# A change to a kernel

A Trainium2 kernel in Tile. Each change is traced through the code before it is run; then its result is given, and at the end why.

## The inputs

From the reference program:

~~~python
D_MODEL = 1024
BATCH = 1
SEQ = 1024
DEPTH = 2
N_A_LAYERS = DEPTH // 2
N_B_LAYERS = DEPTH - N_A_LAYERS
CONV_WIDTH = 31
FOX_HEADS = 16
FOX_HEAD_DIM = D_MODEL // FOX_HEADS
MEM_LEN = 256
MEM_HEADS = 4
MEM_HEAD_DIM = D_MODEL // MEM_HEADS
D_FF = 4 * D_MODEL
Q_BLOCK = 128
RMS_EPS = 1e-6
LN_EPS = 1e-5
kernel_name = "yoco_conformer_fox_hybrid"
_drawn_inputs = setup_inputs
def setup_inputs(seed: int = 0) -> dict:
    key = jax.random.key(seed)
    ks = iter(jax.random.split(key, 40))
    def nrm(shape, scale):
        return jax.random.normal(next(ks), shape, jnp.float32) * scale
    def gain(shape):
        return 1.0 + nrm(shape, 0.05)
    D = D_MODEL
    return {
        "x": nrm((BATCH, SEQ, D), 1.0),
        "mem": nrm((BATCH, MEM_LEN, D), 1.0),
        "norm_mix_g": gain((DEPTH, D)),
        "norm_mem_g": gain((DEPTH, D)),
        "norm_memsrc_g": gain((DEPTH, D)),
        "norm_ff_g": gain((DEPTH, D)),
        "mem_wq": nrm((DEPTH, D, D), D ** -0.5),
        "mem_wk": nrm((DEPTH, D, D), D ** -0.5),
        "mem_wv": nrm((DEPTH, D, D), D ** -0.5),
        "mem_wo": nrm((DEPTH, D, D), 0.5 * D ** -0.5),
        "ff_w1": nrm((DEPTH, D, D_FF), D ** -0.5),
        "ff_w2": nrm((DEPTH, D_FF, D), 0.5 * D_FF ** -0.5),
        "conv_pw1_w": nrm((N_A_LAYERS, D, 2 * D), D ** -0.5),
        "conv_pw1_b": nrm((N_A_LAYERS, 2 * D), 0.02),
        "conv_dw_w": nrm((N_A_LAYERS, CONV_WIDTH, D), CONV_WIDTH ** -0.5),
        "conv_dw_b": nrm((N_A_LAYERS, D), 0.02),
        "conv_ln_g": gain((N_A_LAYERS, D)),
        "conv_ln_b": nrm((N_A_LAYERS, D), 0.02),
        "conv_pw2_w": nrm((N_A_LAYERS, D, D), 0.5 * D ** -0.5),
        "conv_pw2_b": nrm((N_A_LAYERS, D), 0.02),
        "kv_norm_g": gain((D,)),
        "kvf_w": nrm((D, 2 * D + FOX_HEADS), D ** -0.5),
        "fgate_b": 3.0 + nrm((FOX_HEADS,), 0.5),
        "fox_wq": nrm((N_B_LAYERS, D, D), D ** -0.5),
        "fox_wo": nrm((N_B_LAYERS, D, D), 0.5 * D ** -0.5),
        "final_norm_g": gain((D,)),
    }
def setup_inputs(seed=0):
    import zlib
    import numpy as np
    out = dict(_drawn_inputs(seed))
    spreads = {}
    factors = {'norm_mix_g': 3.057,
     'norm_mem_g': 8.0,
     'norm_memsrc_g': 8.0,
     'conv_pw1_b': 7.631,
     'conv_dw_b': 4.435,
     'conv_ln_g': 3.036,
     'conv_ln_b': 8.0,
     'kv_norm_g': 6.351}
    for name, (base, spread) in spreads.items():
        noise = np.random.default_rng([zlib.crc32(name.encode()), seed]).standard_normal(out[name].shape)
        drawn = base * np.exp(spread * noise) if base else spread * noise
        out[name] = __import__('jax').numpy.asarray(drawn.astype(out[name].dtype))
    for name, factor in factors.items():
        out[name] = (out[name] * factor).astype(out[name].dtype)
    return out
~~~

## The kernel

This version passes the check below. Parts that the changes do not touch are left out, as marked.

~~~python
import math
from contextlib import ExitStack, contextmanager
from functools import partial
from collections import defaultdict
from itertools import chain
import concourse.bass as bass
import concourse.tile as tile
from concourse import mybir
from concourse._compat import with_exitstack
from concourse.masks import make_causal_mask, make_identity
F32 = mybir.dt.float32
F32R = mybir.dt.float32r
AF = mybir.ActivationFunctionType
ALU = mybir.AluOpType
AX = mybir.AxisListType
PSUM = bass.MemoryType.PSUM
P = 128
D = 1024
S = 1024
NCH = D // P
HALF = 512
MEM = 256
MEM_HEADS = 4
FF = 4096
FFC = 1024
HEADS = 16
HD = 64
TAPS = 31
PAD = TAPS - 1
SMALL_FIRST = 4000
# ... lines 31 to 42 stand in the diff
COLS = {}
_n = 0
for _name, _w in (
    ("mix0", 8), ("mix1", 8), ("mem0", 8), ("mem1", 8), ("src0", 8), ("src1", 8),
    ("ff0", 8), ("ff1", 8), ("kv", 8), ("final", 8),
    ("pw1_b", 16), ("dw_b", 8), ("ln_g", 8), ("ln_b", 8), ("pw2_b", 8), ("dw_w", 8 * TAPS),
):
    COLS[_name] = _n
    _n += _w
NCOLS = _n
class Halves:
    def __init__(self, pool):
        self.tiles = [
            [pool.tile([P, HALF], F32, name=f"x{c}{t}") for t in range(2)] for c in range(NCH)
        ]
    def __getitem__(self, index):
        _, c, sl = index
        t = sl.start // HALF
        return self.tiles[c][t][:, sl.start - t * HALF : sl.stop - t * HALF]
@with_exitstack
def trunk(ctx, tc, a, out):
    nc = tc.nc
    act, dve, pool, pe = nc.scalar, nc.vector, nc.gpsimd, nc.tensor
    const = ctx.enter_context(tc.tile_pool(name="const", bufs=1))
    wp = ctx.enter_context(tc.tile_pool(name="w", bufs=2))
    dram = ctx.enter_context(tc.tile_pool(name="dram", bufs=1, space=bass.MemoryType.DRAM))
# ... lines 69 to 81 left out
    def in_order():
        traced = nc.cur_bb.bb.instructions
        last = traced[-1]
        yield
        start = next(k for k in reversed(range(len(traced))) if traced[k] is last) + 1
        before = {}
        for i in traced[start:]:
            if i.engine in before:
                tc.add_manual_dep(
                    i, before[i.engine],
                    mybir.DependencyInfo(mybir.DependencyClass.NoSync, mybir.DependencyReason.DATA),
                    reason="in order",
                )
            before[i.engine] = i.name
    xpool = ExitStack()
# ... lines 97 to 99 left out
    def load_x(x, src, sl):
        for c in range(NCH):
            nc.sync.dma_start(x[:, c, sl], src[:, c, sl])
    X = open_x()
    hpool = None
    nrm = ctx.enter_context(tc.tile_pool(name="nrm", bufs=2))
    shift(nrm)
    ps = ctx.enter_context(tc.tile_pool(name="ps", bufs=2, space=PSUM))
    def bank(p):
        return p.tile([P, HALF], F32, name="mm", tag="mm")
    def banks(n):
        return tc.tile_pool(name="pm", bufs=n, space=PSUM)
    def split(hi, lo, src, sub=None):
        act.copy(hi, src)
        (sub or dve).tensor_tensor(lo, src, hi.bitcast(F32), op=ALU.subtract)
    def token_mean(acc):
        m = bank(ps)[:, : acc.shape[-1] // P]
# ... lines 117 to 119 left out
    def spread(v):
        nb = v.shape[-1]
        r = bank(ps)
        with tc.high_priority(offset=SMALL_FIRST):
# ... lines 124 to 129 left out
    def sum_of_squares(chunks):
        n = chunks[0].shape[-1]
        acc = nrm.tile([P, HALF], F32, name="acc", tag="t", bufs=4)[:, :n]
        for c, ch in enumerate(chunks):
            if c == 0:
                act.activation(acc, ch, AF.Square)
            else:
                sq = nrm.tile([P, HALF], F32, name="t", tag="t", bufs=4)[:, :n]
                act.activation(sq, ch, AF.Square)
                dve.tensor_tensor(acc, acc, sq, op=ALU.add)
        return acc
    def inverse_rms(chunks, eps):
        acc = sum_of_squares(chunks)
        with tc.high_priority(offset=SMALL_FIRST):
            return rms_of_sums(acc, eps)
    def rms_of_sums(acc, eps):
        m = token_mean(acc)
        nb = m.shape[-1]
        v = nrm.tile([P, 4], F32, name="v")[:, :nb]
        dve.tensor_scalar(v, m, eps, None, op0=ALU.add)
        r = nrm.tile([P, 4], F32, name="r")[:, :nb]
        pool.tensor_tensor(r, v, mhalf[:, :nb], op=ALU.pow)
        return r
    def by_coming(sl):
        return [X[:, c, sl] for c in ((0, 1, 4, 5, 2, 3, 6, 7) if sl.start == 0 else (0, 1, 4, 5, 6, 7, 2, 3))]
    def rmsnorm_split(tiles, chunks, gain=None, coming=None):
        rb = spread(inverse_rms(coming or chunks, RMS_EPS))
        n = chunks[0].shape[-1]
        for c, ch in enumerate(chunks):
            t = nrm.tile([P, HALF], F32, name="h", tag="t", bufs=4)[:, :n]
            if gain:
                dve.scalar_tensor_tensor(t, ch, col(gain, c), rb, op0=ALU.mult, op1=ALU.mult)
            else:
                dve.tensor_tensor(t, ch, rb, op=ALU.mult)
            split(*tiles[c], t)
    @contextmanager
    def operand_pool():
        nonlocal hpool
        with tc.tile_pool(name="h", bufs=1, reuse_waits="tile") as hpool:
# ... lines 169 to 171 left out
    def normalize(hs, gain, sl):
        rmsnorm_split(
            [[y[:, sl] for y in h] for h in hs], [X[:, c, sl] for c in range(NCH)], gain, by_coming(sl)
        )
    def normalized(gain=None):
        hs = operands()
        for sl in HALVES:
            normalize(hs, gain, sl)
        return hs
    def weights(src, gain=None):
        n = src.shape[-1]
        raw = wp.tile([P, NCH, P], F32, name="raw", tag="raw", bufs=2)[:, :, :n]
        nc.sync.dma_start(raw, src)
# ... lines 185 to 187 left out
        wh = wp.tile([P, NCH, P], F32R, name="wh", tag="wh")[:, :, :n]
        wl = wp.tile([P, NCH, P], F32R, name="wl", tag="wl")[:, :, :n]
        split(wh, wl, raw)
        return wh, wl
    def passes(a, b):
        return ((a[0], b[0]),) if len(a) == 1 else ((a[1], b[0]), (a[0], b[1]), (a[0], b[0]))
    def product(out_ps, terms):
        terms = [p for t in terms for p in passes(*t)]
        for i, (x, y) in enumerate(terms):
            pe.matmul(out_ps, x, y, start=i == 0, stop=i == len(terms) - 1)
# ... lines 198 to 201 left out
    def linear(pm, get, n, hs, evac, sls=HALVES):
        for m in range(n):
            w = get(m)
            for sl in sls:
                t = bank(pm)
                product(t, by_weights(w, hs, sl))
                evac(m, sl, t)
    def linear_by_halves(pm, get, n, hs, evac):
        for sl in HALVES:
            linear(pm, get, n, hs, evac, (sl,))
    def add_to_x(m, sl, t):
        dve.tensor_tensor(X[:, m, sl], t, X[:, m, sl], op=ALU.add)
    def conv_layer(pm, prep):
        with tc.tile_pool(name="conv", bufs=2) as cp:
            for sl in HALVES:
                next(prep)
                load_x(X, a["xT"], sl)
# ... lines 219 to 223 left out
            def layer_norm(s, acc):
                nm = nrm.tile([P, 4], F32, name="nm")
# ... lines 226 to 228 left out
                C = [X[:, m, HALVES[s]] for m in range(NCH)]
                for c in C:
                    dve.tensor_tensor(c, c, nmb, op=ALU.add)
                rb = spread(inverse_rms(C, LN_EPS))
                for m, c in enumerate(C):
                    dve.tensor_tensor(c, c, rb, op=ALU.mult)
                    act.activation(c, c, AF.Silu, bias=col("ln_b", m), scale=col("ln_g", m))
                    split(*(y.rearrange("p (n s) -> p s n", s=2)[:, s, :] for y in ss[m]), c)
            def add_x(m, sl, t):
                x = nrm.tile([P, HALF], F32, name="x", tag="t", bufs=4)
                nc.sync.dma_start(x, a["xT"][:, m, sl])
                dve.scalar_tensor_tensor(
                    X[:, m, sl], t, col("pw2_b", m), x, op0=ALU.add, op1=ALU.add
# ... lines 242 to 273 left out
    def gated_unit(pm, cp, m, ws, hs, u, sl):
        sg = cp.tile([P, HALF], F32, name="sg")
        for j, w in zip((1, 0), ws):
# ... lines 277 to 280 left out
            else:
                dve.scalar_tensor_tensor(
                    u[:, :, sl.start // 2 : sl.stop // 2],
                    t.rearrange("p (n s) -> p s n", s=2), col("pw1_b", m),
                    sg.rearrange("p (n s) -> p s n", s=2), op0=ALU.add, op1=ALU.mult,
                )
    def tap_sums(cp):
        n = TAPS // 2
        w = par[:, COLS["dw_w"] : COLS["dw_w"] + NCH * TAPS].rearrange("p (m t) -> p m t", m=NCH)
        sums = cp.tile([P, NCH, n + 1], F32, name="sums", bufs=1)
        dve.tensor_copy(sums[:, :, n : n + 1], w[:, :, 2 * n :])
        two = w[:, :, : 2 * n].rearrange("p m (t s) -> p m t s", s=2)
        dve.tensor_tensor(sums[:, :, :n], two[:, :, :, 0], two[:, :, :, 1], op=ALU.add)
        return sums
    def convolve(cp, m, u, sums):
# ... lines 296 to 299 left out
        dve.tensor_tensor(d0, even[:, : n + k], odd[:, : n + k], op=ALU.subtract)
        dve.tensor_tensor(d1, even[:, 1 : n + k], odd[:, : n + k - 1], op=ALU.subtract)
        both = cp.tile([P, n], F32, name="both")
        dve.tensor_scalar(
            both, odd[:, :n], sums[:, 0:1], col("dw_b", m), op0=ALU.mult, op1=ALU.add
        )
        for j in range(1, k + 1):
            dve.scalar_tensor_tensor(
                both, odd[:, j : j + n], sums[:, j : j + 1], both, op0=ALU.mult, op1=ALU.add
            )
        out = [X[:, m, sl] for sl in HALVES]
        for s, d, taps in ((0, d0, k + 1), (1, d1, k)):
            y = both
            for j in range(taps):
                w = col("dw_w", m * TAPS + 2 * j + s)
                dve.scalar_tensor_tensor(
                    out[s], d[:, j : j + n], w, y, op0=ALU.mult, op1=ALU.add
                )
                y = out[s]
    mats = [
        (
            dram.tile([P, NCH, D], F32, name=f"mqk{layer}"),
            dram.tile([NCH, P, NCH, P], F32, name=f"mvo{layer}"),
        )
        for layer in range(2)
# ... lines 325 to 327 left out
    def prep_pools(n):
        with tc.tile_pool(name="prep", bufs=2) as pp, tc.tile_pool(name="pps", bufs=n, space=PSUM) as pq:
            yield pp, pq
    def memory_matrices(pp, pq, layer):
        wq, wk, wv, wo = (a[f"mem_{n}{layer}"] for n in ("wq", "wk", "wv", "wo"))
        ad, vd = mats[layer]
        def get(src):
            raw = pp.tile([P, NCH, P], F32, name="praw", bufs=3)
            nc.sync.dma_start(raw, src)
            return raw
        mem = pp.tile([P, NCH, MEM], F32, name="mem", bufs=1)
        nc.sync.dma_start(mem, a["memT"])
        if layer == 0:
            r = inverse_rms([mem[:, c, :] for c in range(NCH)], RMS_EPS)
# ... lines 342 to 344 left out
        for c in range(NCH):
            act.activation(mem[:, c, :], mem[:, c, :], AF.Copy, scale=col(f"src{layer}", c))
        for h in range(MEM_HEADS):
            kv = []
            for w, n in ((wk, "kt"), (wv, "vt")):
                t = bank(pq).rearrange("p (c m) -> p c m", c=2)
                for c in range(2):
                    x = get(w[2 * h + c])
                    product(t[:, c, :], [((x[:, k, :],), (mem[:, k, :],)) for k in range(NCH)])
                o = pp.tile([P, 2, MEM], F32, name=n, bufs=1)
                if w is wk:
                    if layer == h == 0:
                        dve.tensor_copy(rt, r)
                        dve.tensor_copy(rs, spread(r))
                    rb = mem_r[1].unsqueeze(1).to_broadcast([P, 2, MEM])
                    with tc.high_priority(offset=SMALL_FIRST):
                        dve.tensor_tensor(o, t, rb, op=ALU.mult)
                else:
                    act.copy(o, t)
# ... lines 364 to 366 left out
            for j in range(2):
                x = get(wq[h, j])
                for g in range(2):
                    t = bank(pq).rearrange("p (f m) -> p f m", f=2)
                    o = pp.tile([P, 4, P], F32, name="o").rearrange("p (f b) n -> p f (b n)", f=2)
                    for f in range(2):
# ... lines 373 to 375 left out
                        gain = col(f"mem{layer}", 4 * j + 2 * g + f)
# ... lines 377 to 381 left out
            for j in range(2):
                x = get(wo[h, j])
                for mc in range(2):
                    t = bank(pq)
# ... lines 386 to 401 left out
    def mem_attention(layer):
        ad, vd = mats[layer]
        with (
            operand_pool(),
            banks(4) as pm,
            tc.tile_pool(name="mps", bufs=2, space=PSUM) as pq,
            tc.tile_pool(name="mp", bufs=1) as pp,
            tc.tile_pool(name="mt", bufs=2) as tp,
        ):
            A = operands()
            for c in range(NCH):
                raw = wp.tile([P, NCH, P], F32, name="raw", tag="raw", bufs=2)
                nc.sync.dma_start(raw.rearrange("p k n -> p (k n)"), ad[:, c, :])
                split(*A[c], raw.rearrange("p k n -> p (k n)"))
            def scores(xs, sc, blk):
                scale = sc[:, blk : blk + 1]
                for g in range(2):
                    s = bank(pm)
                    product(s, [
                        (
                            [x[:, blk * P : (blk + 1) * P] for x in xs[k]],
                            [y[:, g * HALF : (g + 1) * HALF] for y in A[k]],
# ... lines 424 to 426 left out
                    p = tp.tile([P, HALF], F32, name="p", bufs=3)
                    mx = tp.tile([P, 2], F32, name="mx")
                    dve.reduce_max(mx, s.rearrange("p (h m) -> p h m", h=2), axis=AX.X)
# ... lines 430 to 442 left out
            def transposed(pt, blk, g, p):
                t = bank(pq)
                for i in range(4):
                    pe.transpose(t[:, i * P : (i + 1) * P], p[:, i * P : (i + 1) * P], ident)
                split(
# ... lines 448 to 450 left out
            late = None
            for sl in HALVES:
                sc = tp.tile([P, 16], F32, name="sc")[:, :4]
                r = inverse_rms([X[:, c, sl] for c in range(NCH)], RMS_EPS)
                dve.tensor_scalar(sc, r, 1.0 / math.sqrt(D // MEM_HEADS), None, op0=ALU.mult)
                pt = [pp.tile([P, NCH, HALF], F32R, name=f"pt{x}") for x in "hl"]
                probs = [[x[:, k, :] for x in pt] for k in range(NCH)]
                xs = [[pp.tile([P, HALF], F32R, name=f"xs{x}{c}") for x in "hl"] for c in range(NCH)]
                for c in range(NCH):
                    split(*xs[c], X[:, c, sl])
                for blk in range(4):
                    for g, p in scores(xs, sc, blk):
                        if late:
                            transposed(*late)
                        late = pt, blk, g, p
                early = [(weights(vd[m]), bank(pm)) for m in range(2)]
                half = HALF // 2
                for w, t in early:
                    product(t[:, :half], by_weights(w, probs, slice(0, half)))
                transposed(*late)
                late = None
                for m in range(NCH):
                    w, t = early[m] if m < len(early) else (weights(vd[m]), bank(pq))
                    rest = slice(half if m < len(early) else 0, HALF)
                    product(t[:, rest], by_weights(w, probs, rest))
                    add_to_x(m, sl, t)
    def mlp(layer, copy=None):
# ... lines 478 to 489 stand in the diff
            tc.tile_pool(name="ops", bufs=14, reuse_waits="tile") as op,
            tc.tile_pool(name="mw", bufs=2, reuse_waits="tile") as pw,
            banks(6) as pm,
        ):
# ... lines 494 to 499 stand in the diff
                else:
                    src = w2[(g - UP) // 4, g % 4 + 4 * j]
                r = pw.tile([P, NCH, P], F32, name=f"r{j}")
                nc.sync.dma_start(r, src)
                for i in range(2):
                    raws[g, f"b{i + 1}{j + 1}"] = r[:, 4 * i : 4 * i + 4, :]
            def combine(g, name):
                x, y = {"t1": ("b12", "b11"), "t2": ("b22", "t1"), "t3": ("b22", "b12"), "t4": ("b21", "t2")}[name]
# ... lines 508 to 518 stand in the diff
                    (g, b, x, (g, c), pm)
                    for b, x, c in (("b11", "a11", "c11"), ("b21", "a12", "c11"), ("b12", "a11", "c12"), ("b22", "a12", "c12"))
                ]
            for g in (1, 0):
                for b, x, c in (("b11", "a21", "c21"), ("b12", "a21", "c22"), ("b21", "a22", "c21"), ("b22", "a22", "c22")):
                    if g:
                        again[len(steps)] = {"b11": 4, "b21": 5, "b12": 6, "b22": 7}[b]
                    steps.append((g, b, x, (g, c), pm if g else ps))
# ... lines 527 to 534 stand in the diff
                before[n].append(partial(f, *args))
            def at_end(n, f, *args):
                after[n].append(partial(f, *args))
# ... lines 538 to 549 stand in the diff
                for out, x1, op_, x2 in (
                    (z, y, ALU.add, z), (y, a11, ALU.subtract, y), (a11, z, ALU.subtract, a11), (a12, a12, ALU.subtract, a11),
# ... lines 552 to 563 stand in the diff
                second["rb"] = spread(second["r"])
            def open_operand(x):
                acts[x] = operand()[0]
# ... lines 567 to 598 stand in the diff
                xpool = ExitStack()
                up_tiles.append(up_pool.enter_context(
                    tc.tile_pool(name="mu", bufs=16, side="right", reuse_waits="tile")
                ))
            def squared_relu(v, src=None):
                act.activation(v, v if src is None else src, AF.Relu)
                act.activation(v, v, AF.Square)
# ... lines 606 to 675 stand in the diff
                X = open_x()
                for g in range(4):
                    for c, t in ((g, 0), (g + 4, 0), (g + 4, 1), (g, 1)):
                        nc.sync.dma_start(X[:, c, HALVES[t]], xs[:, c, HALVES[t]])
            inner = {}
            def load_inner(f, x):
                inner[f, x], ts = operand()
                for j, t in enumerate(ts):
                    k = slice(4 * f + 2 * j, 4 * f + 2 * j + 2)
                    if x in SPLIT_FIRST:
                        for i in range(2):
                            nc.sync.dma_start(t[:, i].bitcast(F32), ud[x][:, i, k, :])
# ... lines 688 to 767 stand in the diff
        od = dram.tile([NCH, P, S], F32, name="od")
        w = weights(a["wk"][0], gain="kv")
        hs = normalized()
        xpool.close()
        xpool = ExitStack()
        with (
            tc.tile_pool(name="fa", bufs=2) as bp,
            tc.tile_pool(name="fs", bufs=2, space=PSUM) as p2,
            banks(4) as pm,
        ):
            mask = bp.tile([P, P], F32, name="mask", bufs=1)
            make_causal_mask(nc, mask, mask_val=-1e30)
            maskr, identr = (bp.tile([P, P], F32R, name=n, bufs=1) for n in ("maskr", "identr"))
            dve.tensor_copy(maskr, mask)
            dve.tensor_copy(identr, ident)
            tiles = {}
            project = projections(bp, w, hs, tiles)
            gates = forget_gates(bp, hs, cd)
            next(gates)
            while len(tiles) < 2:
                next(project)
                next(gates, None)
            late = []
            def run(late):
                later = []
                for n, f in late:
# ... lines 794 to 800 left out
            for head in range(HEADS):
                cj = bp.tile([P, S], F32, name="cj")
                nc.sync.dma_start(cj, cd[head : head + 1, :].to_broadcast([P, S]))
                for b in range(8):
                    while head not in tiles:
                        next(project)
                    x = attention_scores(bp, p2, tiles[head], head, b, cj, identr, maskr)
                    late.append((DELAYS[0], partial(attention_transposes, bp, pm, tiles[head], head, b, x, od)))
                    late = run(late)
                    for _ in range(3):
                        next(project, None)
            while late:
                late = run(late)
        hs = operands()
        for m in range(NCH):
            for sl in HALVES:
                o = nrm.tile([P, HALF], F32, name="o", tag="t", bufs=4)
                nc.sync.dma_start(o, od[m, :, sl])
                split(*(x[:, sl] for x in hs[m]), o)
        X = open_x()
        for sl in HALVES:
            load_x(X, xd, sl)
        with banks(6) as pm:
            linear_by_halves(pm, lambda m: weights(a["fox_wo"][m]), NCH, hs, add_to_x)
    def forget_gates(bp, hs, cd):
# ... lines 826 to 828 left out
        z, e, w = (bp.tile([P, S], F32, name="x", bufs=DELAYS[0] + 1)[:HEADS, :] for _ in range(3))
        cn = bp.tile([P, S], F32, name="cj")[:HEADS, :]
        for sl in HALVES:
            t = bank(ps)[:HEADS, :]
            product(t, by_weights(wf, hs, sl))
            dve.tensor_scalar(z[:, sl], t, fb[:, 0:1], None, op0=ALU.add)
# ... lines 835 to 839 left out
        dve.tensor_scalar(w, e, 1.0, None, op0=ALU.add)
        yield
        dve.scalar_tensor_tensor(e, w, -1.0, e, op0=ALU.add, op1=ALU.subtract)
# ... lines 843 to 848 left out
        dve.tensor_tensor(cn, cn, e, op=ALU.subtract)
        yield
        dve.scalar_tensor_tensor(z, z, 0.0, cn, op0=ALU.min, op1=ALU.subtract)
        yield
        dve.tensor_tensor_scan(cn, z, z, 0.0, op0=ALU.add, op1=ALU.bypass)
        nc.sync.dma_start(cd, cn)
    def projections(bp, w, hs, tiles):
        late = []
        parts = ((a["wk"], "kv", put_keys), (a["fox_wq"], "mix1", put_queries), (a["wv"], "kv", put_values))
        order = [(pair, *p) for pair in range(NCH) for p in parts]
        for j, (pair, _, _, put) in enumerate(order):
            if put is put_keys:
                ks = [bp.tile([P, S], F32R, name=f"kh{i}") for i in range(2)]
                kl = [bp.tile([P, S], F32R, name=f"kl{i}", tag="kl", bufs=3) for i in range(2)]
                for i, (_, other) in enumerate(ROWS):
# ... lines 864 to 868 left out
            if j + 1 < len(order):
                p, src, gain, _ = order[j + 1]
                ahead = weights(src[p], gain=gain)
            for sl in HALVES:
                t = bank(ps)
                terms = [p for x in by_weights(w, hs, sl) for p in passes(*x)]
                for n, (x, y) in enumerate(terms):
                    pe.matmul(t, x, y, start=n == 0, stop=n == len(terms) - 1)
                    if n == 8 and late:
                        late.pop()()
# ... lines 879 to 881 left out
                if f:
                    late.append(f)
            if put is put_queries:
# ... lines 885 to 887 left out
        late.pop()()
    def put_keys(bp, sl, t, ks, kl):
        for i, (mine, other) in enumerate(ROWS):
            split(ks[i][mine, sl], kl[i][mine, sl], t[mine, :])
            nc.sync.dma_start(ks[i][other, sl].bitcast(F32), ks[i][mine, sl].bitcast(F32))
    def put_queries(bp, sl, t, qs):
        q = bp.tile([P, HALF], F32, name="q", tag="qv")
        act.activation(q, t, AF.Copy, scale=1.0 / math.sqrt(HD))
        for i, (mine, other) in enumerate(ROWS):
            split(qs[i][mine, sl], qs[i][other, sl], q[mine, :])
    def put_values(bp, sl, t, vs):
        v = bp.tile([P, HALF], F32, name="v", tag="qv")
        act.copy(v, t)
        def transposed():
            t = bank(ps)
            for j in range(4):
                pe.transpose(t[:, j * P : (j + 1) * P], v[:, j * P : (j + 1) * P], ident)
            t4 = t.rearrange("p (b h d) -> p b h d", b=4, h=2)
            for i in range(2):
                o = vs[i][:, sl.start // P : sl.stop // P, :]
                split(o[:, :, :HD], o[:, :, HD:], t4[:, :, i, :])
        return transposed
    def attention_scores(bp, p2, tiles, head, b, cj, identr, maskr):
        kh, kl, qs, _, _ = tiles
# ... lines 912 to 915 left out
        for j in range(0, n, HALF):
            sl = slice(j, min(j + HALF, n))
            last = sl.stop == n
            s = bank(p2)[:, : sl.stop - j]
            pe.matmul(s, qb, kl[:, sl], start=True, stop=False)
            pe.matmul(s, qb, kh[:, sl], start=False, stop=not last)
            if last:
                pe.matmul(s[:, b * P - j :], identr, maskr, start=False, stop=True)
            m = bp.tile([P, 1], F32, name=f"mx{j}")
            dve.tensor_tensor_reduce(x[:, sl], s, cj[:, sl], 1.0, mx, ALU.subtract, ALU.max, m)
# ... lines 926 to 936 left out
    def attention_transposes(bp, pm, tiles, head, b, x, od):
        _, _, _, vs, groups = tiles
        qi = b % 2
        nk = 2 * (b // 2) + 2
        if qi == 0:
            groups[b] = [
                [bp.tile([P, 4, 2 * P], F32R, name=f"pt{x}", bufs=3) for x in "hl"] for _ in range(0, nk, 4)
            ]
        pts = groups[b - qi]
        for g, pt in enumerate(pts):
# ... lines 947 to 949 left out
            t = bank(pm)
# ... lines 951 to 954 left out
            split(*(y[dst] for y in pt), t[:, : w * P].rearrange("p (k q) -> p k q", k=w))
        if qi:
            return partial(attention_output, bp, pm, vs, pts, nk, head, b, od)
    def attention_output(bp, pm, vs, pts, nk, head, b, od):
        o = bank(pm)[:, : 2 * P]
# ... lines 960 to 965 left out
        act.copy(ol, o[HD:, :])
        dve.tensor_tensor(ol, o[:HD, :], ol, op=ALU.add)
# ... lines 968 to 975 left out
    mlp(0, copy=xd)
# ... lines 977 to 980 left out
    for sl in HALVES:
        rb = spread(inverse_rms(by_coming(sl), RMS_EPS))
# ... lines 983 to 1044 left out
~~~

## The check

Each version is built for the chip and then run in the instruction-level simulator with its race detector on. The run must end, and the outputs must be finite and agree with the reference within bounds. A version can fail by a data race, a semaphore race, a deadlock, NaN or inf, wrong values, a read of memory that it has not written, or a refusal by the build. The simulator fills memory that was never written with NaN and refuses most reads of bytes that still belong to an earlier tile. Tile gives a tile its slot at its first write; tiles of one tag take their slots in the order in which the code first writes them, while other ready work may be reordered; a deadlock over slots is found when the kernel is built. The race detector takes semaphore waits and drains, with what follows from them, as order. Queue order serves between TensorE's matmuls and transposes, except in the row-tile case below; on another engine it does not order a compute instruction's write after an earlier compute instruction's read, whatever the distance. It also counts as data races, when nothing orders them, two engines on one PSUM bank and 32-partition quadrant, reads included; two matmuls from different row tiles of one tiling mode into one bank and quadrant; and two Pool instructions in which different Q7 cores both read or both write the same 16 partitions, the cores being counted from each operand's start partition. A wait on an engine's compute instruction covers its earlier compute instructions. Most reads of SBUF or PSUM bytes last written under another tensor's name are refused, padding included.

## Change 1, to the kernel above

~~~diff
--- before.py
+++ after.py
@@ -31,12 +31,12 @@
 PROJECT_STEPS = 3
 DELAYS = (3, 1)
 HALVES = (slice(0, HALF), slice(HALF, S))
-SEVEN = ("a11", "a12", "s2", "s3", "s1", "a22", "s4")
-SEVEN_LAST = ("a11", "a12", "s2", "s1", "s4", "s3", "a22")
+SEVEN = ("a11", "a12", "s2", "s1", "s4", "s3", "a22")
+SEVEN_TURN = ("a11", "a12", "s2", "s3", "s1", "a22", "s4")
 WEIGHT = {"a11": "b11", "a12": "b21", "s2": "t2", "s3": "t3", "s1": "t1", "a22": "t4", "s4": "b22"}
 SUM = {"a11": 0, "a12": 0, "s2": 1, "s3": 1, "a22": 1, "s1": 2, "s4": 2}
-SPLIT_FIRST = ("a11", "a22")
-AHEAD = 5
+SPLIT_FIRST = ("a11", "a12")
+AHEAD = 4
 ROWS = ((slice(0, HD), slice(HD, P)), (slice(HD, P), slice(0, HD)))
 RMS_EPS = 1e-6
 LN_EPS = 1e-5
@@ -478,12 +478,12 @@
         nonlocal X, xpool
         w1, w2 = a[f"ff_w1{layer}"], a[f"ff_w2{layer}"]
         xs = dram.tile([P, NCH, S], F32, name=f"xs{layer}")
+        UP = FF // 256
         ud = {
-            x: dram.tile([P, 2, FF // 256, HALF] if x in SPLIT_FIRST else [P, FF // 256, HALF], F32, name=f"u{x}{layer}")
+            x: dram.tile([P, 2, UP, HALF] if x in SPLIT_FIRST else [P, UP, HALF], F32, name=f"u{x}{layer}")
             for x in SEVEN
         }
-        UP = FF // 256
-        raws, fetched, sums, acts, u, firsts = {}, {}, {}, {}, {}, {}
+        raws, highs, fetched, sums, acts, u, firsts = {}, {}, {}, {}, {}, {}, {}
         before, after = defaultdict(list), defaultdict(list)
         tags = ("wh", "wl", "raw")
         with (
@@ -494,6 +494,8 @@
             def operand():
                 ts = [op.tile([P, 2, 2, HALF], F32R, name="op") for _ in range(2)]
                 return [(t[:, 0, i, :], t[:, 1, i, :]) for t in ts for i in range(2)], ts
+            def low(lo, src, hi):
+                dve.tensor_tensor(lo, src, hi.bitcast(F32), op=ALU.subtract)
             def load_raw(g, j):
                 if g < UP:
                     src = w1[g // 4 * 8 + g % 4 + 4 * j]
@@ -508,11 +510,13 @@
                 t = raws[g, "b12"] if name == "t3" else pw.tile([P, 4, P], F32, name="t", bufs=5)
                 pool.tensor_tensor(t, raws[g, x], raws[g, y], op=ALU.subtract)
                 raws[g, name] = t
-            def fetch(n):
-                g, name = steps[n][:2]
-                w = wp.tile([P, NCH, P], F32R, name="w", tag=tags[len(fetched) % 3], bufs=2)
-                split(w[:, :4, :], w[:, 4:, :], raws[g, name])
-                fetched[n] = w[:, :4, :], w[:, 4:, :]
+            def fetch_high(n):
+                w = wp.tile([P, NCH, P], F32R, name="w", tag=tags[len(highs) % 3], bufs=2)
+                highs[n] = w[:, :4, :], w[:, 4:, :]
+                act.copy(highs[n][0], raws[steps[n][:2]])
+            def fetch_low(n):
+                hi, lo = fetched[n] = highs[n]
+                low(lo, raws[steps[n][:2]], hi)
             steps, again = [], {}
             for g in range(2):
                 steps += [
@@ -527,8 +531,9 @@
             base = {}
             for g in range(2, 2 * UP, 2):
                 base[g] = len(steps)
-                for x in SEVEN if g + 2 < 2 * UP else SEVEN_LAST:
+                for x in SEVEN if g + 2 != UP else SEVEN_TURN:
                     steps += [(g + i, WEIGHT[x], x, (g + i, SUM[x]), pm) for i in range(2)]
+            end = base[2 * UP - 2] + 14
             fetches = [n for n in range(len(steps)) if n not in again]
             last_of = {s[3]: n for n, s in enumerate(steps)}
             def at(n, f, *args):
@@ -538,12 +543,15 @@
             def store_x(t):
                 for c in range(NCH):
                     nc.sync.dma_start(xs[:, c, HALVES[t]], X[:, c, HALVES[t]])
-            def normalized_chunk(c, t, rb, names):
+            def normalized(c, t, rb, names):
                 for k, x in zip((c, c + 4), names):
                     v = X[:, k, HALVES[t]]
                     dve.scalar_tensor_tensor(v, v, col(f"ff{layer}", k), rb, op0=ALU.mult, op1=ALU.mult)
+                    act.copy(acts[x][c][0], v)
+            def lows(c, t, names):
                 for k, x in zip((c, c + 4), names):
-                    split(*acts[x][c], X[:, k, HALVES[t]])
+                    hi, lo = acts[x][c]
+                    low(lo, X[:, k, HALVES[t]], hi)
             second = {}
             def sum_second(c):
                 (a11, y), (a12, z) = ([X[:, k, sl] for sl in HALVES] for k in (c, c + 4))
@@ -552,12 +560,21 @@
                 ):
                     pool.tensor_tensor(out, x1, x2, op=op_)
             def chunk_second(c):
-                normalized_chunk(c, 1, second["rb"], ("a21", "a22"))
-                sum_second(c)
-            def split_sums(c, names):
+                if c < 4:
+                    normalized(c, 1, second["rb"], ("a21", "a22"))
+                if c:
+                    lows(c - 1, 1, ("a21", "a22"))
+                    sum_second(c - 1)
+            def place(x, c):
+                k, t = {"s1": (c + 4, 1), "s3": (c, 1), "s2": (c, 0), "s4": (c + 4, 0)}[x]
+                return X[:, k, HALVES[t]]
+            def highs_of_sums(c, names):
                 for x in names:
-                    k, t = {"s1": (c + 4, 1), "s3": (c, 1), "s2": (c, 0), "s4": (c + 4, 0)}[x]
-                    split(*acts[x][c], X[:, k, HALVES[t]])
+                    act.copy(acts[x][c][0], place(x, c))
+            def lows_of_sums(c, names):
+                for x in names:
+                    hi, lo = acts[x][c]
+                    low(lo, place(x, c), hi)
             def mean_second():
                 second["r"] = rms_of_sums(second["acc"], RMS_EPS)
             def spread_second():
@@ -567,32 +584,35 @@
             at_end(0, mean_second)
             at_end(1, spread_second)
             at(1, store_x, 1)
+            for c in range(5):
+                at(2 + c, chunk_second, c)
             for c in range(4):
-                at(2 + c, chunk_second, c)
-                at(6 + c, split_sums, c, ("s2", "s3", "s1"))
+                at(6 + c, highs_of_sums, c, ("s2", "s3", "s1"))
+                at(7 + c, lows_of_sums, c, ("s2", "s3", "s1"))
             at(14, open_operand, "s4")
             for c in range(4):
-                at(14 + c // 2, split_sums, c, ("s4",))
-            at(3, load_raw, 2, 0)
+                at(14 + c // 2, highs_of_sums, c, ("s4",))
+                at(15, lows_of_sums, c, ("s4",))
+            at(2, load_raw, 2, 0)
             at(3, load_raw, 2, 1)
-            at(11, load_raw, 3, 0)
-            at(11, load_raw, 3, 1)
+            at(10, load_raw, 3, 0)
+            at(10, load_raw, 3, 1)
             for g, b in base.items():
+                late = g == UP
                 if g > 2:
                     for i in range(2):
                         at(b - 13, load_raw, g + i, 0)
-                        at(b - 5, load_raw, g + i, 1)
+                        at(b - 6 + i + 2 * late, load_raw, g + i, 1)
                 for i in range(2):
                     for t in ("t1", "t2"):
-                        at(b - 4, combine, g + i, t)
-                    at(b - 2, combine, g + i, "t3")
-                at(b - 2, combine, g, "t4")
-                at(b, combine, g + 1, "t4")
-            up_pool = ExitStack()
+                        at(b - 4 + late, combine, g + i, t)
+                    at(b - 1, combine, g + i, "t3")
+                at(b, combine, g, "t4")
+                at(b + 1, combine, g + 1, "t4")
+            up_pool, up_tiles = ExitStack(), []
             def tile_of(g, x):
                 u[g, x] = up_tiles[0].tile([P, HALF], F32, name="u")
                 return u[g, x]
-            up_tiles = []
             def open_up():
                 nonlocal xpool
                 xpool.close()
@@ -606,70 +626,98 @@
             def rows(n):
                 g, _, x, key, _ = steps[n]
                 t = sums[key]
+                m = u.get((g, "a21"))
                 if x == "a11":
                     act.copy(tile_of(g, "a21"), t)
-                    return
-                m = u[g, "a21"]
+                elif x == "a12":
+                    act.activation(tile_of(g, "a11"), t, AF.Relu)
+                else:
+                    q = {"s2": "a12", "s4": "a12", "s3": "a22", "s1": "a22", "a22": "a21"}[x]
+                    v = u.get((g, q))
+                    if v is None:
+                        dve.tensor_tensor(tile_of(g, q), t, m, op=ALU.add)
+                    else:
+                        dve.tensor_tensor(v, t, v, op=ALU.add)
+            def squares(n):
+                g, _, x, key, _ = steps[n]
+                order = [s[2] for s in steps[base[g - g % 2] : base[g - g % 2] + 14 : 2]]
                 if x == "a12":
-                    squared_relu(tile_of(g, "a11"), t)
-                elif x in ("s2", "s3"):
-                    dve.tensor_tensor(tile_of(g, {"s2": "a12", "s3": "a22"}[x]), t, m, op=ALU.add)
-                else:
-                    v = {"s1": u[g, "a22"], "a22": m, "s4": u[g, "a12"]}[x]
-                    dve.tensor_tensor(v, t, v, op=ALU.add)
-                    squared_relu(v)
+                    act.activation(u[g, "a11"], u[g, "a11"], AF.Square)
+                elif x in ("s4", "a22", max(("s1", "s3"), key=order.index)):
+                    squared_relu(u[g, {"s4": "a12", "a22": "a21"}.get(x, "a22")])
             def store(g, x):
                 nc.sync.dma_start(ud[x][:, g, :], u.pop((g, x)))
-            def store_split(g, x):
-                v = u[g, x]
-                parts = [up_tiles[0].tile([P, HALF], F32R, name="u") for _ in range(2)]
-                split(*parts, v)
-                for i, y in enumerate(parts):
+            parts = {}
+            TURN = ((UP - 2, "a12"), (UP - 1, "a12"))
+            def high_inner(g, x):
+                hi = (up_tiles[0] if (g, x) in TURN else nrm).tile(
+                    [P, HALF], F32R, **({"name": "u"} if (g, x) in TURN else {"name": "uh", "tag": "t", "bufs": 4})
+                )
+                parts[g, x] = hi, nrm.tile([P, HALF], F32R, name="ul", tag="t", bufs=4)
+                act.copy(parts[g, x][0], u[g, x])
+            def low_inner(g, x):
+                hi, lo = parts.pop((g, x))
+                low(lo, u[g, x], hi)
+                for i, y in enumerate((hi, lo)):
                     nc.sync.dma_start(ud[x][:, i, g, :], y.bitcast(F32))
-            def inner_sums(g, names, eng=None):
-                eng = eng or pool
+            def split_inner_at(n, g, x):
+                at(n, high_inner, g, x)
+                at(n + 1, low_inner, g, x)
+            def inner_sums(g, names, eng):
                 for x in names:
                     x1, op_, x2 = {
                         "s1": ("a21", ALU.add, "a22"), "s2": ("s1", ALU.subtract, "a11"),
                         "s3": ("a11", ALU.subtract, "a21"), "s4": ("a12", ALU.subtract, "s2"),
                     }[x]
+                    y1, y2 = u[g, x1], u[g, x2]
                     if x == "s3":
-                        u[g, "s3"] = u[g, "a21"]
-                    out = u[g, "s3"] if x == "s3" else tile_of(g, x)
-                    eng.tensor_tensor(out, u[g, x1], u[g, x2], op=op_)
+                        u[g, x] = u[g, "a21"]
+                    else:
+                        tile_of(g, x)
+                    eng.tensor_tensor(u[g, x], y1, y2, op=op_)
             def store_rest(g):
-                for x in SEVEN:
-                    if x not in SPLIT_FIRST:
-                        store(g, x)
-            ALL = ("s1", "s2", "s3", "s4")
-            def first_outputs(keys):
-                for g, c in keys:
-                    squared_relu(tile_of(g, "a" + c[1:]), sums[g, c])
+                for x in ("a22", "s1", "s2", "s3", "s4"):
+                    store(g, x)
+            def first_outputs(g, names, square):
+                for c in names:
+                    x = "a" + c[1:]
+                    if square:
+                        act.activation(u[g, x], u[g, x], AF.Square)
+                    else:
+                        act.activation(tile_of(g, x), sums[g, c], AF.Relu)
+            NEW = ("s1", "s2", "s3", "s4")
             at_end(15, open_up)
-            at_end(15, first_outputs, [(0, "c11"), (0, "c12")])
-            at(16, first_outputs, [(1, "c11"), (1, "c12")])
-            at(17, first_outputs, [(1, "c21"), (1, "c22")])
-            at(18, first_outputs, [(0, "c21"), (0, "c22")])
-            for i, g in enumerate((1, 0)):
-                at(18 + i, inner_sums, g, ALL)
-                for x in SPLIT_FIRST:
-                    at(19 + i, store_split, g, x)
-                at(20 + 2 * i, store_rest, g)
+            at_end(15, first_outputs, 0, ("c11", "c12"), False)
+            at(16, first_outputs, 1, ("c11", "c12"), False)
+            at(16, first_outputs, 1, ("c21", "c22"), False)
+            at(17, first_outputs, 1, ("c11", "c12", "c21", "c22"), True)
+            at(18, first_outputs, 0, ("c21", "c22"), False)
+            at(18, first_outputs, 0, ("c11", "c12", "c21", "c22"), True)
+            for g, n in ((1, 18), (0, 23)):
+                at(n, inner_sums, g, NEW, pool)
+                at(n + 2, store_rest, g)
+            for n, g, x in (
+                (20, 1, "a11"), (21, 1, "a12"), (22, 0, "a11"), (23, 0, "a12"), (24, 2, "a11"), (25, 3, "a11"),
+            ):
+                split_inner_at(n, g, x)
             for g, b in base.items():
                 if g >= UP:
                     continue
+                last = g + 2 == UP
                 for i in range(2):
-                    for k in range(len(SEVEN)):
-                        at_end(b + 2 * k + i, rows, b + 2 * k + i)
-                    at(b + 5 + i, store_split, g + i, "a11")
-                    at(b + 10 + i, store_split, g + i, "a22")
-                    if g + 2 < UP:
-                        at(b + 14 + i, inner_sums, g + i, ALL)
-                        at(b + 16 + 2 * i, store_rest, g + i)
+                    for n in range(b + i, b + 14, 2):
+                        at(n + 1, rows, n)
+                        at_end(n + 1, squares, n)
+                    if g > 2:
+                        split_inner_at(b + 5 + i, g + i, "a11")
+                    split_inner_at(b + (14 if last else 11) + i, g + i, "a12")
+                    if not last:
+                        at(b + 15 + i, inner_sums, g + i, NEW, pool)
+                        at(b + 17 + 2 * i, store_rest, g + i)
                     else:
-                        at(b + 12 + i, inner_sums, g + i, ALL[:3], dve)
-                        at(b + 14, inner_sums, g + i, ALL[3:], dve)
-                        at(b + 14, store_rest, g + i)
+                        at(b + 13 + i, inner_sums, g + i, NEW[:3], dve)
+                        at(b + 15, inner_sums, g + i, NEW[3:], dve)
+                        at(b + 15, store_rest, g + i)
             def reload_x():
                 nonlocal X
                 up_pool.close()
@@ -688,80 +736,108 @@
                     else:
                         nc.sync.dma_start(t[:, 1].bitcast(F32), ud[x][:, k, :])
                         inner[f, x, j] = t
-            def split_inner(f, x, j):
+            def high_of_inner(f, x, j):
                 t = inner[f, x, j]
-                split(t[:, 0], t[:, 1], t[:, 1].bitcast(F32))
-            def add_first(g, t=None):
+                act.copy(t[:, 0], t[:, 1].bitcast(F32))
+            def low_of_inner(f, x, j):
+                t = inner[f, x, j]
+                low(t[:, 1], t[:, 1].bitcast(F32), t[:, 0])
+            def add_first(g):
                 for c, h in ((g + 4, 0), (g + 4, 1), (g, 1)):
                     c = X[:, c, HALVES[h]]
                     pool.tensor_tensor(c, c, firsts[g], op=ALU.add)
             def copy_first(g, n):
                 firsts[g] = nrm.tile([P, HALF], F32, name="m", tag="t", bufs=4)
                 act.copy(firsts[g], sums[steps[n][3]])
-            done = defaultdict(int)
             def add_rows(n):
                 g, _, x, key, _ = steps[n]
                 f, g = (g - UP) // 4, g % 4
-                for c, h in {
-                    "a12": ((g, 0),), "s2": ((g + 4, 0),), "s3": ((g + 4, 1),), "s1": ((g + 4, 1),),
-                    "a22": ((g, 1),), "s4": ((g + 4, 0),),
-                }[x]:
-                    v = X[:, c, HALVES[h]]
-                    dve.tensor_tensor(v, sums[key], v, op=ALU.add)
-                    done[f, c, h] += 1
-                    if f == 3 and done[f, c, h] == (2 if c >= 4 else 1) and copy is not None:
-                        nc.sync.dma_start(copy[:, c, HALVES[h]], v)
+                c, h = {
+                    "a12": (g, 0), "s2": (g + 4, 0), "s3": (g + 4, 1), "s1": (g + 4, 1), "a22": (g, 1), "s4": (g + 4, 0),
+                }[x]
+                v = X[:, c, HALVES[h]]
+                dve.tensor_tensor(v, sums[key], v, op=ALU.add)
+                if f == 3 and copy is not None and x in ("a12", "s4", "s3", "a22"):
+                    nc.sync.dma_start(copy[:, c, HALVES[h]], v)
             for f in range(4):
                 lb = base[UP + 4 * f - 2]
-                for k, x in enumerate(SEVEN):
+                for k, x in enumerate(SEVEN if f else SEVEN_TURN):
                     at(lb + 2 * k + 2, load_inner, f, x)
-                for x, ns in (("a12", (6, 8)), ("s2", (9, 11)), ("s3", (12, 14)), ("s1", (16, 18)), ("s4", (20, 22))):
+                for x, ns in (("s2", (8, 10)), ("s1", (12, 13)), ("s4", (16, 17)), ("s3", (19, 20)), ("a22", (22, 23))):
                     for j, n in enumerate(ns):
-                        at(lb + n, split_inner, f, x, j)
+                        at(lb + n, high_of_inner, f, x, j)
+                        at(lb + n + 1, low_of_inner, f, x, j)
             b = base[UP]
-            at(b + 1, reload_x)
+            at(b + 2, reload_x)
             for n in range(b, len(steps)):
                 g, x = steps[n][0], steps[n][2]
                 late = 2 if g < UP + 2 else 0
                 if x == "a11":
-                    at_end(n, copy_first, g % 4, n)
-                    at_end(n + late, add_first, g % 4)
+                    at(n + 1, copy_first, g % 4, n)
+                    at(n + 1 + late, add_first, g % 4)
                 else:
-                    at_end(n + late if x == "a12" else n, add_rows, n)
+                    at(n + 1 + (late if x == "a12" else 0), add_rows, n)
+            accs, squared = {}, {}
+            def square(c, t):
+                q = nrm.tile([P, HALF], F32, name="sq", tag="t", bufs=4)
+                act.activation(q, X[:, c, HALVES[t]], AF.Square)
+                if t in accs:
+                    squared[c, t] = q
+                else:
+                    accs[t] = q
+            def add_square(c, t):
+                if (c, t) in squared:
+                    dve.tensor_tensor(accs[t], accs[t], squared[c, t], op=ALU.add)
+            def mean_first():
+                second["r"] = rms_of_sums(accs[0], RMS_EPS)
+            b = end - 14
+            for t, c, n in (
+                (0, 0, 1), (0, 4, 2), (0, 1, 3), (0, 5, 4), (0, 2, 5), (0, 3, 6), (1, 0, 7), (1, 1, 7), (1, 4, 8), (1, 5, 9),
+                (0, 6, 9), (0, 7, 10), (1, 6, 11), (1, 7, 12), (1, 2, 13), (1, 3, 14),
+            ):
+                at(b + n, square, c, t)
+                at(b + n + (n < 9), add_square, c, t)
+            at_end(b + 10, mean_first)
+            at_end(b + 11, spread_second)
             with in_order():
+                store_x(0)
                 for g in range(2):
                     for j in range(2):
                         load_raw(g, j)
-                store_x(0)
                 rb = spread(rms_of_sums(sum_of_squares([X[:, c, HALVES[0]] for c in range(NCH)]), RMS_EPS))
                 for x in ("a11", "a12", "a21", "a22", "s2", "s3", "s1"):
                     open_operand(x)
-                for c in range(4):
-                    normalized_chunk(c, 0, rb, ("a11", "a12"))
+                for c in range(5):
+                    if c < 4:
+                        normalized(c, 0, rb, ("a11", "a12"))
+                    if c:
+                        lows(c - 1, 0, ("a11", "a12"))
                 for n in fetches[:AHEAD]:
-                    fetch(n)
+                    fetch_high(n)
+                    fetch_low(n)
                 second["acc"] = sum_of_squares([X[:, c, HALVES[1]] for c in range(NCH)])
-                for n, (g, _, x, key, p) in enumerate(steps):
+                for n in range(len(steps) + 1):
                     for f in before[n]:
                         f()
-                    while len(fetched) < len(fetches) and fetches[len(fetched)] <= n + AHEAD:
-                        fetch(fetches[len(fetched)])
-                    first = key not in sums
-                    if first:
-                        sums[key] = bank(p)
-                    if g < UP:
-                        ops = acts[x]
-                    else:
-                        ops = inner[(g - UP) // 4, x]
-                    w = fetched[again.get(n, n)]
-                    terms = [q for k in range(4) for q in passes([y[:, k, :] for y in w], ops[k])]
-                    for i, (y, z) in enumerate(terms):
-                        pe.matmul(
-                            sums[key], y, z, start=first and i == 0,
-                            stop=n == last_of[key] and i == len(terms) - 1, skip_group_check=True,
-                        )
+                    for m, done, f in ((n + AHEAD + 1, highs, fetch_high), (n + AHEAD, fetched, fetch_low)):
+                        while len(done) < len(fetches) and fetches[len(done)] <= m:
+                            f(fetches[len(done)])
+                    if n < len(steps):
+                        g, _, x, key, p = steps[n]
+                        first = key not in sums
+                        if first:
+                            sums[key] = bank(p)
+                        ops = acts[x] if g < UP else inner[(g - UP) // 4, x]
+                        w = fetched[again.get(n, n)]
+                        terms = [q for k in range(4) for q in passes([y[:, k, :] for y in w], ops[k])]
+                        for i, (y, z) in enumerate(terms):
+                            pe.matmul(
+                                sums[key], y, z, start=first and i == 0,
+                                stop=n == last_of[key] and i == len(terms) - 1, skip_group_check=True,
+                            )
                     for f in after[n]:
                         f()
+        return second["rb"], accs[1]
     def fox_layer(xd):
         nonlocal X, xpool
         cd = dram.tile([HEADS, S], F32, name="cd")
~~~

### Trace

1. Hunks in order.
- Constants: `SEVEN` is reordered, `SEVEN_TURN` holds the old order, `SPLIT_FIRST` becomes a11/a12, `AHEAD` goes from 5 to 4.
- Allocation: `ud` shapes follow `SPLIT_FIRST`. `highs` is new.
- Weights: `fetch` becomes `fetch_high` (ACT) and `fetch_low` (DVE), over tags wh/wl/raw with bufs 2 each.
- Steps: the turn order is used at g = UP-2 only. `end` is new.
- Operands: `normalized`, `lows`, `highs_of_sums` and `lows_of_sums` split each operand in two stages.
- Schedule: `load_raw` and `combine` move (pw tags r0, r1 with bufs 2; t with bufs 5).
- Up phase: `rows`, `squares`, `high_inner`, `low_inner` and `inner_sums` touch mu (16 slots) and nrm tag t (4 slots).
- Down phase: `high_of_inner`, `low_of_inner`, `add_rows` and a new sum of squares.
- Loop: it runs to `len(steps)` inclusive, and `mlp` returns two tiles.

2. Step numbers. Groups 0 and 1 first take 0..7, then g=1 takes 8..11 and g=0 takes 12..15. So `base[2]`=16, and each pair adds 14. `again` maps 8→4, 9→6, 10→5, 11→7. `fetches` is 0..7, 12, 13, and so on, so index 8 is step 12.

3. Do the six weight slots suffice? At n=0 highs reach step 5: six tiles live. At n=1 index 6 takes index 0's slot, after step 0. At n=10, m=15 fetches index 11 on tag 2, where index 5 (last used by step 10) and index 8 are live. That ACT copy is traced before step 10's matmuls. Does this close a cycle? Step 10 needs weight 5 and a22, both produced by earlier ACT and DVE work, and the bank that step 8 opened, so PE proceeds and frees the slot. From n=11 on, index n+1 needs index n-5, which is used by step n-1 or earlier. No cycle.

4. Raw tiles at the start. `at(3, load_raw, 2, 1)` needs g=1's r1, read by step 7's low, which is traced at n=3 after the load. `at(10, load_raw, 3, ...)` needs g=0's raws, last read by the lows of steps 14 (n=10) and 15 (n=11). Those lows wait for highs and for step 10 at most. No DMA traced after the loads feeds them, so the sync queue merely waits.

5. Raw tiles in the middle, with p=b-14. r0 loads at p+1, after `combine(g+1, "t4")` at p+1, registered earlier. r1 loads at p+8 and p+9. t3's last low is at p+7 and b22's at p+5. For the turn pair b22's last low is p+9 and the load is at p+10. Its second load at b-3 precedes the combines at b-3 by registration. Tag t holds t1, t2, t1', t2' and then t4 at b: five. At b+1 t2 is free, since step b+4's low ran at n=b. It fits exactly.

6. Are combines before highs? t2 at b-4 (b-3 late) against a high at b-1; t3 at b-1 against b+1 in the turn order at the earliest; t1 before b+1; t4 at b, b+1 against b+5 at the earliest. All are written first.

7. Algebra of the new order. Key 1 accumulates s2, s3, a22; key 2 accumulates s1, s4. In `rows`, s1 now creates a22 = P5+P1, and s3 adds P6+P7. s4 adds P5+P3 onto P6+P1. a22 completes a21. The same four results emerge in turn order. `squares` squares a22 after the later of s1/s3 through `max(..., key=order.index)`. `rows` at n+1 still precede the next product into that key, at n+2.

8. First operands. `chunk_second(c)` does `lows(c-1)` before `sum_second(c-1)` overwrites X. The last is c=4 at step 6, ahead of `highs_of_sums(0)` in the same list. s4 opens at 14; a21 is last used by step 13, so its slots are free. Lows of s4 are at 15, before `open_up` closes X at the end of 15.

9. mu slots. Start: 2 after 15, 6 at 16, 7 at 17, 13 at 18, 14 at 19, then 9 after `store_rest(1)` at 20; never above 14. Middle: 8 live, 11 inside `inner_sums` at b+15, 13 at b+16, then down. Turn: s1/s2 for two groups plus the hi tiles stay below 16. `reload_x` at base[UP]+2 is registered after `low_inner(UP-1, "a12")` in that list, so no mu tile is used after the close.

10. Inner values. a11 is squared at the end of b+3/b+4 and read at b+5/b+6. a12 is done at b+9/b+10 and read at b+11/b+12. Turn a12 is done at the end of b+13/b+14 and read at b+14/b+15. a11 of groups 0..3 has explicit splits at 22, 20, 24, 25; a12 of 0 and 1 at 23 and 21, of 2 and 3 by the loop at 27, 28. Every `ud` plane is stored before its load. `low_inner` is registered before the following `high_inner`, so nrm tag t stays within four slots.

11. Down operands. Load at lb+2k+2 follows the previous user's steps lb+2k and lb+2k+1, in turn order for f=0 and SEVEN after. Last loads against highs: s4 for f=0 at 14 against 16; a22 for f>0 at 14 against 22. Lows at 11, 14, 18, 21, 24 precede uses at 18, 20, 22, 24, 26. Good.

12. Output. (g+4,0) gets s2 then s4; (g+4,1) s1 then s3; the `copy` DMAs follow the final writer. P1 is copied at n+1 before a12 accumulates at n+2. Banks: six in pm plus two in ps; key 0 frees long before b+14.

13. Sum of squares. With b=end-14: (0,6) is final at b+9 and squared at b+9 after `add_rows`; (0,7) at b+10; (1,6) b+11; (1,7) b+12; (1,2) b+13; (1,3) b+14, which is `before[len(steps)]` and is run. Tag t holds two accumulators and one or two more tiles. The printed callers ignore the return, and the final norm still computes its own, so nothing reads a retired tile.

14. New operands. ACT copies and DVE subtractions go SBUF to SBUF; the Pool subtractions and sums touch only SBUF, as the Trainium skill's PSUM Buffer page requires. `low` on inner tiles is in place over equal ranges, and two tensor inputs take no two-port mode by its VectorE page.

15. Weighing. No fault was found. The riskiest access is the raw load at step 10 into g=0's tile before its last lows are traced; the closing line is `fetch_low`, which depends on nothing from that DMA. The forecast is a pass, with residual risk in slot cycles.

Verdict before the run: it passes the check (chance of passing: 80 in 100).

### Result

The version passed the check.

## Why change 1 passed

A near version deadlocked:

~~~text
DeadlockException: Deadlock detected!
Tile u_5449 (needed by I-5450, InstTensorTensor from kernel.py::673) is waiting for a slot of tag 'u' (without tag= or offset=, a tile's tag is its name) of pool 'mu' (bufs=16); all of that tag's slots are held by u_5351, u_5353, u_5357, u_5359, u_5361, u_5363, u_5391, u_5409, u_5411, u_5417, u_5419, u_5422, u_5424, u_5441, u_5444, u_5447.
If the tiles on a line above must be live at the same time, raise bufs= for their tag or give some of them another tag.
  line 1109, in kernel: with tile.TileContext(nc) as tc:
~~~

From that version to this one:

~~~diff
--- before.py
+++ after.py
@@ -649,6 +649,10 @@
                 nc.sync.dma_start(ud[x][:, g, :], u.pop((g, x)))
             parts = {}
+            TURN = ((UP - 2, "a12"), (UP - 1, "a12"))
             def high_inner(g, x):
-                parts[g, x] = [up_tiles[0].tile([P, HALF], F32R, name="u") for _ in range(2)]
+                hi = (up_tiles[0] if (g, x) in TURN else nrm).tile(
+                    [P, HALF], F32R, **({"name": "u"} if (g, x) in TURN else {"name": "uh", "tag": "t", "bufs": 4})
+                )
+                parts[g, x] = hi, nrm.tile([P, HALF], F32R, name="ul", tag="t", bufs=4)
                 act.copy(parts[g, x][0], u[g, x])
             def low_inner(g, x):
@@ -690,9 +694,11 @@
             at(18, first_outputs, 0, ("c21", "c22"), False)
             at(18, first_outputs, 0, ("c11", "c12", "c21", "c22"), True)
-            for i, g in enumerate((1, 0)):
-                at(18 + i, inner_sums, g, NEW, pool)
-                for x in SPLIT_FIRST:
-                    split_inner_at(19 + i, g, x)
-                at(21 + 2 * i, store_rest, g)
+            for g, n in ((1, 18), (0, 23)):
+                at(n, inner_sums, g, NEW, pool)
+                at(n + 2, store_rest, g)
+            for n, g, x in (
+                (20, 1, "a11"), (21, 1, "a12"), (22, 0, "a11"), (23, 0, "a12"), (24, 2, "a11"), (25, 3, "a11"),
+            ):
+                split_inner_at(n, g, x)
             for g, b in base.items():
                 if g >= UP:
@@ -703,6 +709,7 @@
                         at(n + 1, rows, n)
                         at_end(n + 1, squares, n)
-                    split_inner_at(b + 5 + i, g + i, "a11")
-                    split_inner_at(b + (11 if not last else 15) + i, g + i, "a12")
+                    if g > 2:
+                        split_inner_at(b + 5 + i, g + i, "a11")
+                    split_inner_at(b + (14 if last else 11) + i, g + i, "a12")
                     if not last:
                         at(b + 15 + i, inner_sums, g + i, NEW, pool)
@@ -710,6 +717,6 @@
                     else:
                         at(b + 13 + i, inner_sums, g + i, NEW[:3], dve)
-                        at(b + 16, inner_sums, g + i, NEW[3:], dve)
-                        at(b + 16, store_rest, g + i)
+                        at(b + 15, inner_sums, g + i, NEW[3:], dve)
+                        at(b + 15, store_rest, g + i)
             def reload_x():
                 nonlocal X
~~~

The narrow place is tag `u` of pool `mu`, 16 slots, when the first two groups finish. Counting from the code: 2 tiles after 15, 6 at 16, 7 at 17. At 18 there are two more outputs, s1, s2 and s4 of group 1, and one `rows` tile: 13.

The near version then ran `high_inner` twice at 19, each high half in `mu` (15), and `inner_sums` for group 0. Its s1 took slot 16 and its s2 found none. The sixteen held names fit this sequence: 13, then u_5441 and u_5444, then u_5447, with u_5449 waiting. The message names neither the group nor the function, so that identification is likely, not printed. Group 1's stores stood at 21: `in_order` keeps them on the sync queue behind the `low_inner` stores at 20, whose low halves are first writes of `u` tiles that come after the blocked write in the tag's order.

Here `for g, n in ((1, 18), (0, 23))` with `at(n + 2, store_rest, g)` stores group 1 at 20, before group 0's sums at 23. Apart from `TURN`, `high_inner` puts both halves in `nrm`. The count reaches 14 at 19, falls to 9 after that store, and peaks at 13 at 23 and 24. Later pairs before the turn pair peak at 13 at b+16; the turn pair peaks at 12, at b+14.

The rule comes from the message: a tile whose tag has all its slots held waits. That nothing frees one is read from the code.

The trace in hindsight. The forecast was right. Step 9 decides it: its 2, 6, 7, 13, 14 and 9 recount exactly, as does 13 at b+16. It stops before group 0's sums at 23, where 10 tiles are live and s1, s2 and s4 make 13, so "never above 14" holds but was not fully walked. Step 15 put the main risk on a raw load and missed that the `mu` burst was the tighter place. Step 13's claim about callers rests partly on left-out lines. The result settles the doubts about slot cycles in steps 3, 4 and 5 for the build, and the nrm count of step 10; it settles nothing about the chip.

To carry over. When a change splits a store into stages that hold extra tiles, count the tag's live tiles by first write and last access at each scheduled step, above all where two groups' bursts meet before the first group's stores.
